# A change to a kernel

A Trainium2 kernel in Tile for eight cores. Each change is traced through the code before it is run; then its result is given, and at the end why.

## The reference

~~~python
import jax, jax.numpy as jnp
from jax import lax
import numpy as np
D_MODEL = 1024
BATCH = 1
SEQ = 512
DEPTH = 1
D_CONV = 512
CONV_GROUPS = 8
CONV_WIDTH = 3
HG_HEADS = 4
HG_KD = 128
HG_VD = 128
D_HG = HG_HEADS * HG_KD
D_MIX = D_CONV + D_HG
D_IN = 3 * D_CONV + 4 * D_HG
CHUNK = 32
PEER_HEADS = 8
N_KEYS = 128
N_EXPERTS = N_KEYS * N_KEYS
D_QUERY = 256
HALF_Q = D_QUERY // 2
PEER_TOPK = 16
TOKEN_BLOCK = 128
EPS = 1e-6
kernel_name = "hymba_conv_hgrn2_peer_block"
def rmsnorm(x, gain):
    x32 = x.astype(jnp.float32)
    y = x32 * lax.rsqrt(jnp.mean(x32 * x32, axis=-1, keepdims=True) + EPS)
    return (y * gain.astype(jnp.float32)).astype(x.dtype)
def group_rmsnorm(x, gain, groups):
    shp = x.shape
    xg = x.reshape(shp[:-1] + (groups, shp[-1] // groups)).astype(jnp.float32)
    y = xg * lax.rsqrt(jnp.mean(xg * xg, axis=-1, keepdims=True) + EPS)
    return (y.reshape(shp) * gain.astype(jnp.float32)).astype(x.dtype)
def short_conv_mixer(c_gate, h, b_gate, conv_w, gain):
    u = c_gate * h
    s = u.shape[1]
    up = jnp.pad(u, ((0, 0), (CONV_WIDTH - 1, 0), (0, 0)))
    y = conv_w[0] * up[:, 0:s]
    for j in range(1, CONV_WIDTH):
        y = y + conv_w[j] * up[:, j:j + s]
    y = b_gate * y
    return group_rmsnorm(y, gain, CONV_GROUPS)
def hgrn2_mixer(q, f_pre, v, g, lb, gain):
    f32 = jnp.float32
    bsz, s, _ = q.shape
    n_chunks = s // CHUNK
    def heads(t):
        return t.reshape(bsz, n_chunks, CHUNK, HG_HEADS, -1).transpose(0, 3, 1, 2, 4)
    qh = heads(jax.nn.silu(q.astype(f32)) * (HG_KD ** -0.5))
    f = lb + (1.0 - lb) * jax.nn.sigmoid(f_pre.astype(f32))
    kh = heads(1.0 - f)
    logf = heads(jnp.log(f))
    vh = heads(v.astype(f32))
    G = jnp.cumsum(logf, axis=3)
    G_last = G[:, :, :, -1:, :]
    q_dec = qh * jnp.exp(G)
    k_dec = kh * jnp.exp(-G)
    causal = jnp.tril(jnp.ones((CHUNK, CHUNK), dtype=bool))
    A = jnp.einsum('bhnck,bhnsk->bhncs', q_dec, k_dec)
    A = jnp.where(causal, A, 0.0)
    o_intra = jnp.einsum('bhncs,bhnsv->bhncv', A, vh)
    k_end = kh * jnp.exp(G_last - G)
    decay = jnp.exp(G_last[:, :, :, 0, :])
    def step(state, xs):
        dec_n, k_n, v_n, q_n = xs
        o_n = jnp.einsum('bhck,bhkv->bhcv', q_n, state)
        state = dec_n[..., None] * state + jnp.einsum('bhck,bhcv->bhkv', k_n, v_n)
        return state, o_n
    state0 = jnp.zeros((bsz, HG_HEADS, HG_KD, HG_VD), f32)
    _, o_inter = lax.scan(step, state0, (jnp.moveaxis(decay, 2, 0), jnp.moveaxis(k_end, 2, 0),
                                         jnp.moveaxis(vh, 2, 0), jnp.moveaxis(q_dec, 2, 0)))
    o = o_intra + jnp.moveaxis(o_inter, 0, 2)
    o = o * lax.rsqrt(jnp.mean(o * o, axis=-1, keepdims=True) + EPS) * gain.astype(f32)
    o = o * jax.nn.silu(heads(g.astype(f32)))
    o = o.transpose(0, 2, 3, 1, 4).reshape(bsz, s, HG_HEADS * HG_VD)
    return o.astype(q.dtype)
def peer_ffn(x, wq, keys, u_tab, v_tab):
    bsz, s, d = x.shape
    t = bsz * s
    xt = x.reshape(t, d)
    q = (xt @ wq).reshape(t, PEER_HEADS, 2, HALF_Q)
    scores = jnp.einsum('thpd,hpnd->thpn', q, keys).astype(jnp.float32)
    s_top, i_top = lax.top_k(scores, PEER_TOPK)
    cand = (s_top[:, :, 0, :, None] + s_top[:, :, 1, None, :]).reshape(t, PEER_HEADS, PEER_TOPK * PEER_TOPK)
    c_score, c_idx = lax.top_k(cand, PEER_TOPK)
    i1 = jnp.take_along_axis(i_top[:, :, 0], c_idx // PEER_TOPK, axis=-1)
    i2 = jnp.take_along_axis(i_top[:, :, 1], c_idx % PEER_TOPK, axis=-1)
    expert = i1 * N_KEYS + i2
    gates = jax.nn.softmax(c_score, axis=-1)
    n_blocks = t // TOKEN_BLOCK
    def block(args):
        xb, eb, gb = args
        u = jnp.take(u_tab, eb, axis=0)
        a = jax.nn.gelu(jnp.einsum('td,thkd->thk', xb, u).astype(jnp.float32), approximate=False)
        w = (gb * a).astype(xb.dtype)
        vv = jnp.take(v_tab, eb, axis=0)
        return jnp.einsum('thk,thkd->td', w, vv)
    y = lax.map(block, (xt.reshape(n_blocks, TOKEN_BLOCK, d),
                        expert.reshape(n_blocks, TOKEN_BLOCK, PEER_HEADS, PEER_TOPK),
                        gates.reshape(n_blocks, TOKEN_BLOCK, PEER_HEADS, PEER_TOPK)))
    return y.reshape(bsz, s, d)
def setup_float32(seed: int = 0) -> dict:
    key = jax.random.key(0)
    ks = jax.random.split(key, 16)
    f32 = jnp.float32
    nrm = lambda k, shp: jax.random.normal(k, shp, f32)
    return {
        "x": nrm(ks[0], (BATCH, SEQ, D_MODEL)),
        "norm_mix": 1.0 + 0.02 * nrm(ks[1], (DEPTH, D_MODEL)),
        "w_in": nrm(ks[2], (DEPTH, D_MODEL, D_IN)) * D_MODEL ** -0.5,
        "conv_w": nrm(ks[3], (DEPTH, CONV_WIDTH, D_CONV)) * CONV_WIDTH ** -0.5,
        "conv_gain": 1.0 + 0.02 * nrm(ks[4], (DEPTH, D_CONV)),
        "hg_lb_logits": 0.1 * nrm(ks[5], (DEPTH + 1, D_HG)),
        "hg_gain": 1.0 + 0.02 * nrm(ks[6], (DEPTH, HG_VD)),
        "w_out": nrm(ks[7], (DEPTH, D_MIX, D_MODEL)) * D_MIX ** -0.5,
        "norm_ffn": 1.0 + 0.02 * nrm(ks[8], (DEPTH, D_MODEL)),
        "peer_wq": nrm(ks[9], (DEPTH, D_MODEL, PEER_HEADS * D_QUERY)) * D_MODEL ** -0.5,
        "peer_keys": nrm(ks[10], (DEPTH, PEER_HEADS, 2, N_KEYS, HALF_Q)) * HALF_Q ** -0.5,
        "peer_u": nrm(ks[11], (DEPTH, N_EXPERTS, D_MODEL)) * D_MODEL ** -0.5,
        "peer_v": nrm(ks[12], (DEPTH, N_EXPERTS, D_MODEL)) * PEER_HEADS ** -0.5,
        "norm_f": 1.0 + 0.02 * nrm(ks[13], (D_MODEL,)),
    }
def reference_float32(x, norm_mix, w_in, conv_w, conv_gain, hg_lb_logits, hg_gain, w_out,
              norm_ffn, peer_wq, peer_keys, peer_u, peer_v, norm_f):
    lb_all = jnp.cumsum(jax.nn.softmax(hg_lb_logits.astype(jnp.float32), axis=0), axis=0)
    splits = [D_CONV, 2 * D_CONV, 3 * D_CONV, 3 * D_CONV + D_HG, 3 * D_CONV + 2 * D_HG, 3 * D_CONV + 3 * D_HG]
    for l in range(DEPTH):
        h = rmsnorm(x, norm_mix[l])
        proj = h @ w_in[l]
        c_gate, hc, b_gate, q, f_pre, v, g = jnp.split(proj, splits, axis=-1)
        conv_out = short_conv_mixer(c_gate, hc, b_gate, conv_w[l], conv_gain[l])
        hg_out = hgrn2_mixer(q, f_pre, v, g, lb_all[l], hg_gain[l])
        mix = jnp.concatenate([conv_out, hg_out], axis=-1)
        x = x + mix @ w_out[l]
        h2 = rmsnorm(x, norm_ffn[l])
        x = x + peer_ffn(h2, peer_wq[l], peer_keys[l], peer_u[l], peer_v[l])
    return rmsnorm(x, norm_f)
_drawn_inputs = setup_float32
def setup_float32(seed=0):
    import zlib
    import numpy as np
    out = dict(_drawn_inputs(seed))
    spreads = {}
    factors = {'conv_gain': 8.456,
     'hg_lb_logits': 5.408,
     'hg_gain': 12.493,
     'norm_ffn': 8.644,
     'norm_f': 7.547}
    for name, (base, spread) in spreads.items():
        noise = np.random.default_rng([zlib.crc32(name.encode()), seed]).standard_normal(out[name].shape)
        drawn = base * np.exp(spread * noise) if base else spread * noise
        out[name] = __import__('jax').numpy.asarray(drawn.astype(out[name].dtype))
    for name, factor in factors.items():
        out[name] = (out[name] * factor).astype(out[name].dtype)
    return out
def setup_inputs():
    return {k: jnp.asarray(v).astype(jnp.bfloat16) for k, v in setup_float32(0).items()}
def reference(**inputs):
    out = reference_float32(**{k: v.astype(jnp.float32) for k, v in inputs.items()})
    return jax.tree.map(lambda v: v.astype(jnp.bfloat16), out)
~~~

## The kernel

This version passes the check below. Parts that the changes do not touch are left out, as marked.

~~~python
from contextlib import ExitStack
from concourse import mybir
import concourse.bass as bass
BF = mybir.dt.bfloat16
F32 = mybir.dt.float32
U32 = mybir.dt.uint32
U16 = mybir.dt.uint16
U8 = mybir.dt.uint8
AF = mybir.ActivationFunctionType
OP = mybir.AluOpType
EPS = 1e-6
G8 = [list(range(8))]
# ... lines 13 to 24 left out
NB = 1
TB = 512 // NB
TO = 64 // NB
# ... lines 28 to 30 left out
NT = TB // 128
NC = TB // 32
GB = 4 // NB
CB = [(0, 1, 16), (1, 1, 8), (2, 2, 5), (4, 4, 3), (8, 8, 1)]
NCAND = sum(na * nb for _, na, nb in CB)
def kernel(tc, ins, outs):
    nc = tc.nc
    with ExitStack() as st:
        body(st, tc, nc, ins, outs)
def body(st, tc, nc, ins, outs):
    cst = st.enter_context(tc.sbuf_pool(name="cst", bufs=1))
    wk = st.enter_context(tc.sbuf_pool(name="wk", bufs=1))
    mstack = ExitStack()
    mp = mstack.enter_context(tc.sbuf_pool(name="mp", bufs=1))
    ps = st.enter_context(tc.psum_pool(name="ps", bufs=1))
    dr = st.enter_context(tc.tile_pool(name="dr", bufs=1, space=bass.MemoryType.DRAM))
    def bank(name, k, dt=F32):
        return ps.tile([128, 512 if dt == F32 else 1024], dt, name=name, tag=f"k{k}", bufs=1)
    def after(later, *earlier):
        for e in earlier:
            tc.add_manual_dep(later.ins, e.ins.name, mybir.DependencyInfo(mybir.DependencyClass.NoSync, mybir.DependencyReason.DATA), reason="order")
        return later
    class InOrder:
        def __init__(self, eng):
            self.eng, self.last = eng, None
        def __getattr__(self, name):
            fn = getattr(self.eng, name)
            def call(*a, **k):
                got = fn(*a, **k)
                if self.last is not None:
                    after(got, self.last)
                self.last = got
                return got
            return call
    ve, ac, pe = InOrder(nc.vector), InOrder(nc.scalar), InOrder(nc.tensor)
    prm = cst.tile([24, 128], BF, name="prm")
# ... lines 67 to 77 stand in the diff
            if red:
                kw["op"] = op
            inc = cc.remote_dma_broadcast_einops(o, i, remote_sem=cc.sems[0], **kw)
            cc.wait_inc(cc.sems[0], inc, acquire=[o], acquire_for_writing=[i] if red else [])
    x_in = ins["x"][0]
    xt = mp.tile([128, 4, 1024], BF, name="xt")
    for t in range(4):
# ... lines 85 to 87 left out
    wt = mp.tile([128, 8, 576], BF, name="wt")
    wr = ins["w_in"][0].rearrange("(k p) c -> p k c", p=128)
    for dst, off, n, idx in ((0, 2048, 128, hid), (256, 512, 64, pid), (320, 2560, 64, pid), (128, 1536, 128, hid),
                             (384, 0, 64, pid), (448, 3072, 64, pid), (512, 1024, 64, pid)):
        nc.sync.dma_start(out=wt[:, :, dst:dst + n], in_=wr[:, :, bass.ds(idx * n + off, n)])
    wq = mp.tile([128, 8, 256], BF, name="wq")
    nc.sync.dma_start(out=wq[:], in_=ins["peer_wq"][0].rearrange("(k p) c -> p k c", p=128))
    kys = mp.tile([128, 2, 128], BF, name="kys")
    nc.sync.dma_start(out=kys[:], in_=ins["peer_keys"][0, 0].rearrange("t n d -> n t d"))
    vs = wk.tile([128, 16, 1024], BF, name="vs")
    u_src = ins["peer_u"][0].rearrange("(i e) d -> e i d", e=128)
    v_src = ins["peer_v"][0].rearrange("(i e) d -> e i d", e=128)
    for c4 in range(2):
        nc.sync.dma_start(out=vs[:, c4 * 4:(c4 + 1) * 4], in_=u_src[:, c4 * 4:(c4 + 1) * 4])
    xown = mp.tile([128, DW], BF, name="xown")
    for d in range(ND):
        nc.sync.dma_start(out=xown[d * TO:(d + 1) * TO, :], in_=x_in[bass.ds(pid * TO, TO), d * DW:(d + 1) * DW])
    wo = mp.tile([128, 8, 1024], BF, name="wo")
    for hf in range(2):
        nc.sync.dma_start(out=wo[hf * 64:(hf + 1) * 64],
# ... lines 108 to 119 stand in the diff
    gp.memset(epst[:], EPS)
    def late_constants():
        ones = cst.tile([128, 64], BF, name="ones")
        gp.memset(ones[:], 1.0)
        rmask = cst.tile([128, 16, 32], F32, name="rmask")
        gp.memset(rmask[:], 1.0)
        gp.memset(rmask[:, :, 0:1], 0.0)
        mask4 = cst.tile([128, 4], BF, name="mask4")
        gp.memset(mask4[:], 1.0)
        gp.affine_select(mask4[:], mask4[:], pattern=[[-32, 4]], compare_op=OP.is_ge, fill=0.0, base=0, channel_multiplier=1)
        gp.affine_select(mask4[:], mask4[:], pattern=[[32, 4]], compare_op=OP.is_ge, fill=0.0, base=31, channel_multiplier=-1)
        cmask = cst.tile([128, 128], BF, name="cmask")
        gp.memset(cmask[:], 1.0)
        gp.affine_select(cmask[:], cmask[:], pattern=[[1, 128]], compare_op=OP.is_ge, fill=0.0, base=0, channel_multiplier=-1)
        for j in range(1, 4):
            gp.affine_select(cmask[:, j * 32:(j + 1) * 32], cmask[:, j * 32:(j + 1) * 32], pattern=[[0, 32]],
                             compare_op=OP.is_ge, fill=0.0, base=-32 * j, channel_multiplier=1)
        pairm = cst.tile([128, ND, TO], F32, name="pairm")
        gp.memset(pairm[:], 0.0)
# ... lines 139 to 148 stand in the diff
    rs = mp.tile([128, NT], F32, name="rs")
    def sumsq(t, lo, hi, eng, acc):
        junk = mp.tile([128, 1024], BF, name="junk", bufs=2)
        if eng is ac:
            ac.activation(junk[:, lo:hi], xt[:, t, lo:hi], AF.Square, accum_out=acc)
        else:
            ve.scalar_tensor_tensor(junk[:, lo:hi], xt[:, t, lo:hi], 1.0, xt[:, t, lo:hi], op0=OP.mult, op1=OP.mult, accum_out=acc)
    sumsq(0, 0, 1024, ac, ss[:, 0:1])
    sumsq(1, 0, 1024, ve, ss[:, 1:2])
    ve.tensor_scalar(rs[:, 0:2], ss[:, 0:2], 1.0 / 1024, EPS, op0=OP.mult, op1=OP.add)
    gp.tensor_tensor(rs[:, 0:2], rs[:, 0:2], mhalf[:, 0:2], op=OP.pow)
# ... lines 160 to 165 stand in the diff
    tps = [bank("tp", k2, BF) for k2 in range(4)]
    def x_transposes(t0):
        for k2 in range(4):
            for kk in range(2):
                for t in (t0, t0 + 1):
                    o0 = kk * 512 + t * 128
                    k = k2 * 2 + kk
                    pe.transpose(tps[k2][:, o0:o0 + 128], xt[:, t, k * 128:(k + 1) * 128], idn[:])
    x_transposes(0)
    ve.tensor_scalar(xt[:, 2], xt[:, 2], rs[:, 2:3], None, op0=OP.mult)
    ve.tensor_scalar(xt[:, 3], xt[:, 3], rs[:, 3:4], None, op0=OP.mult)
    pp = bank("pp", 7, BF)
    pe.transpose(pp[:, 0:24], prm[:], idn[0:24, 0:24])
    prc = cst.tile([128, 24], F32, name="prc")
    ve.tensor_copy(prc[:], pp[:, 0:24])
    lbd = cst.tile([128, 3], F32, name="lbd")
    ve.tensor_sub(lbd[:, 1:2], prc[:, 20:21], prc[:, 21:22])
    ac.activation(lbd[:, 0:1], lbd[:, 1:2], AF.Sigmoid)
    x_transposes(2)
    ones, rmask, mask4, cmask, pairm, pair8 = late_constants()
    dg = cst.tile([64, 3, 64], BF, name="dg")
    for j in range(3):
        gp.tensor_scalar(dg[:, j], idn[0:64, 0:64], prc[0:64, 16 + j:17 + j], None, op0=OP.mult)
    for k in (0, 2, 1, 3, 4, 6, 5, 7):
        src = tps[k // 2][:, k % 2 * 512:(k % 2 + 1) * 512]
        if k in (2, 3, 6):
            ac.activation(ht[:, k], src, AF.Copy, scale=prc[:, k:k + 1])
# ... lines 193 to 204 left out
    def prep_wq(p, k_, eng):
        tp = bank("tq", k_, BF)
        for k in range(8):
            pe.transpose(tp[:, k * 128:(k + 1) * 128], wq[:, k, p * 128:(p + 1) * 128], idn[:])
        evac(eng, wqT[:, p].rearrange("p a b -> p (a b)"), tp[:])
    def prep_ky(k_, eng):
        tp = bank("tky", k_, BF)
        for p in range(2):
            pe.transpose(tp[:, p * 128:(p + 1) * 128], kys[:, p], idn[:])
        evac(eng, kyT[:].rearrange("p a b -> p (a b)"), tp[:, 0:256])
    pms = {}
    def mh_mul(k, k_):
        pm = pms[k] = bank("pm", k_)
        for kk in range(2):
            for p in range(2):
                o0 = kk * 256 + p * 128
                pe.matmul(pm[:, o0:o0 + 128], lhsT=wqT[:, p, k + kk], rhs=kyT[:, p], start=True, stop=True)
    def mh_keep(k, eng):
        evac(eng, mh[:, k:k + 2].rearrange("p a b -> p (a b)"), pms[k][:])
    ut = wk.tile([128, 16, 8, 128], BF, name="ut")
    hold = []
    tus = {}
    def u_turn(i, k_):
        tus[i] = bank("tu", k_, BF)
        for k in range(8):
# ... lines 230 to 235 stand in the diff
            pe.matmul(p[0:m, 0:TB], lhsT=wt[:, k, c0:c0 + m], rhs=ht[:, k], start=(k == 0), stop=(k == 7))
        return p
    pf = proj(0, 128, "pf", 4)
    sf = mp.tile([128, TB], F32, name="sf")
    ac.activation(sf[:], pf[:, 0:TB], AF.Sigmoid)
    ac.preload_act_table_set("natural_log_exp_and_others")
    kh = mp.tile([128, TB], F32, name="kh")
    ve.tensor_scalar(kh[:], sf[:], lbd[:, 2:3], lbd[:, 1:2], op0=OP.mult, op1=OP.add)
# ... lines 244 to 282 stand in the diff
    kvp, kvs = [], []
    for v2 in range(2):
        kv = bank("kv", 2 + v2)
        kvs.append(kv[:, 0:32 * NC].rearrange("p (v n) -> p n v", n=NC))
        ve.memset(kvs[v2][:, 0], 0.0)
        kvp.append(kv)
    for v2 in range(2):
        for t in range(NT):
# ... lines 291 to 352 stand in the diff
    coll(mr[:].rearrange("p r c t -> p r (c t)"), pay[:].rearrange("p s c t -> p s (c t)"), stream="a", rearrange="R p S f -> S p R f")
    prep_wq(1, 1, ve)
# ... lines 355 to 389 stand in the diff
    junk = mp.tile([128, 1024], BF, name="junk", bufs=2)
# ... lines 391 to 398 stand in the diff
    ac.preload_act_table_set("gelu_and_others")
    h2 = mp.tile([128, DW], BF, name="h2")
    ve.tensor_scalar(h2[:], x1[:], r1[:], None, op0=OP.mult)
# ... lines 402 to 407 stand in the diff
                     prc[:, 8:16].rearrange("p (d j) -> p j d", j=NJ).unsqueeze(3).to_broadcast([128, NJ, ND, TO]),
                     op=OP.mult)
    ha = wk.tile([128, 8, 8, TO], BF, name="ha")
    coll(ha[:].rearrange("p r k t -> p r (k t)"), hs[:].rearrange("p k t -> p (k t)"), stream="b", repeat="R p f -> S p R f")
# ... lines 412 to 429 stand in the diff
    gp.iota(iox[:], [[1, 128], [0, 16]], base=0, channel_multiplier=0, allow_small_or_imprecise_dtypes=True)
    R = [dict() for _ in range(GB)]
    def score(g):
        sc = bank("sc", (0, 7, 6, 2)[g])
        hg = w2.tile([128, 8, 8, 16], BF, name="hg", bufs=4)
        (ve if g < 2 else gp).tensor_copy(hg[:], ha[:, :, :, g * 16:(g + 1) * 16].rearrange("p r k t -> p k r t"))
        for k in range(8):
            pe.matmul(sc[:, 0:256], lhsT=hg[:, k].rearrange("p r t -> p (r t)"), rhs=mh[:, k], start=(k == 0), stop=(k == 7))
        R[g]["sc"] = sc
    def route1(g):
        sc = R[g]["sc"]
# ... lines 441 to 508 stand in the diff
        for c in range(3):
            pe.transpose(tp[0:16, c * 128:(c + 1) * 128], lst[:, c], idn[:])
        ls = w2.tile([16, 8, 3, 16], BF, name="ls")
        ac.activation(ls[:].rearrange("k s c t -> k c s t"), tp[0:16, 0:384].rearrange("k (c s t) -> k c s t", c=3, s=8), AF.Copy)
        lr = w2.tile([128, 3, 16], BF, name="lr")
        coll(lr[:].rearrange("p c t -> p (c t)"), ls[:].rearrange("k s c t -> k s (c t)"), stream="l", rearrange="R k S f -> S (R k) f")
        R[g]["lr"] = lr
    def route3(g):
        lr = R[g]["lr"]
        e1 = w2.tile([128, 128, 16], BF, name="e1")
        e2 = w2.tile([128, 128, 16], BF, name="e2")
        shp = [128, 128, 16]
        ve.tensor_tensor(e2[:], iox[:], lr[:, 1].unsqueeze(1).to_broadcast(shp), op=OP.is_equal)
# ... lines 522 to 537 stand in the diff
    ag = w2.tile([128, 16, TB], BF, name="ag", bufs=1)
    def upass(i):
        pu = bank("pu", 4 + i % 2)
        for k in range(8):
# ... lines 542 to 552 stand in the diff
            R[g]["yb"] = w2.tile([128, 1024], BF, name="yb")
        yb = R[g]["yb"]
        py = bank("py", 6 + h)
        for i in range(16):
            pe.matmul(py[:], lhsT=wv[:, i].rearrange("p r t -> p (r t)"),
                      rhs=vs[:, i, h * 512:(h + 1) * 512], start=(i == 0), stop=(i == 15))
        if h == 0:
            ac.activation(yb[:, 0:512], py[:], AF.Copy)
        else:
# ... lines 562 to 607 stand in the diff
~~~

## The check

Each version is built for the chip and then run in the instruction-level simulator with its race detector on. The run must end, and the outputs must be finite and agree with the reference within bounds. A version can fail by a data race, a semaphore race, a deadlock, NaN or inf, wrong values, a read of memory that it has not written, or a refusal by the build. The simulator fills memory that was never written with NaN and refuses most reads of bytes that still belong to an earlier tile. Tile gives a tile its slot at its first write; tiles of one tag take their slots in the order in which the code first writes them, while other ready work may be reordered; a deadlock over slots is found when the kernel is built. The race detector takes semaphore waits and drains, with what follows from them, as order. Queue order serves between TensorE's matmuls and transposes, except in the row-tile case below; on another engine it does not order a compute instruction's write after an earlier compute instruction's read, whatever the distance. It also counts as data races, when nothing orders them, two engines on one PSUM bank and 32-partition quadrant, reads included; two matmuls from different row tiles of one tiling mode into one bank and quadrant; and two Pool instructions in which different Q7 cores both read or both write the same 16 partitions, the cores being counted from each operand's start partition. A wait on an engine's compute instruction covers its earlier compute instructions. Most reads of SBUF or PSUM bytes last written under another tensor's name are refused, padding included.

## Change 1, to the kernel above

~~~diff
--- before.py
+++ after.py
@@ -67,11 +67,7 @@
     ve.memset(prm[:], 0.0)
     ac.dma_start(out=prm[0:8, :], in_=ins["norm_mix"][0].rearrange("(a b) -> a b", b=128))
     ac.dma_start(out=prm[8:16, :], in_=ins["norm_ffn"][0].rearrange("(a b) -> a b", b=128))
-    ac.dma_start(out=prm[16:19, 0:64], in_=ins["conv_w"][0])
-    ac.dma_start(out=prm[19:20, 0:64], in_=ins["conv_gain"][:, :])
     ac.dma_start(out=prm[20:22, :], in_=ins["hg_lb_logits"][:, :])
-    ac.dma_start(out=prm[22:23, 64:128], in_=ins["hg_gain"][:, :])
-    ac.preload_act_table_set("sigmoid_and_others")
     def coll(o, i, op=None, stream=None, **kw):
         red = "reduce" in kw
         with tc.collective(replica_groups=G8, shared_outs=[o], shared_ins=[i] if red else [], sems=1, stream=stream) as cc:
@@ -108,12 +104,15 @@
                           in_=ins["w_out"][0, hf * 512:(hf + 1) * 512].rearrange("(r p) d -> p r d", p=64))
     for c4 in range(2, 4):
         nc.sync.dma_start(out=vs[:, c4 * 4:(c4 + 1) * 4], in_=u_src[:, c4 * 4:(c4 + 1) * 4])
-    gf = cst.tile([128, 128], BF, name="gf")
-    nc.sync.dma_start(out=gf[:], in_=ins["norm_f"].rearrange("(f c) -> f c", f=8).unsqueeze(0).to_broadcast([16, 8, 128]))
+    gf = cst.tile([64, 256], BF, name="gf")
+    nc.sync.dma_start(out=gf[:], in_=ins["norm_f"].rearrange("(f c) -> f c", f=4).unsqueeze(0).to_broadcast([16, 4, 256]))
     gp = InOrder(nc.gpsimd)
     idn = cst.tile([128, 128], BF, name="idn")
     gp.memset(idn[:], 0.0)
     gp.affine_select(idn[:], idn[:], pattern=[[-1, 128]], compare_op=OP.not_equal, fill=1.0, base=0, channel_multiplier=1)
+    gp.dma_start(out=prm[16:19, 0:64], in_=ins["conv_w"][0])
+    gp.dma_start(out=prm[19:20, 0:64], in_=ins["conv_gain"][:, :])
+    gp.dma_start(out=prm[22:23, 64:128], in_=ins["hg_gain"][:, :])
     mhalf = cst.tile([128, 4], F32, name="mhalf")
     gp.memset(mhalf[:], -0.5)
     epst = cst.tile([128, 1], F32, name="epst")
@@ -139,10 +138,10 @@
         for k in range(ND):
             gp.affine_select(pairm[:], pairm[:], pattern=[[0, ND], [-1, TO]], compare_op=OP.not_equal, fill=1.0,
                              base=-TO * k, channel_multiplier=1)
-        pair8 = cst.tile([128, 16, 8], F32, name="pair8")
+        pair8 = cst.tile([64, 16, 4], F32, name="pair8")
         gp.memset(pair8[:], 1.0)
-        gp.affine_select(pair8[:], pair8[:], pattern=[[-8, 16], [0, 8]], compare_op=OP.is_ge, fill=0.0, base=0, channel_multiplier=1)
-        gp.affine_select(pair8[:], pair8[:], pattern=[[8, 16], [0, 8]], compare_op=OP.is_ge, fill=0.0, base=7, channel_multiplier=-1)
+        gp.affine_select(pair8[:], pair8[:], pattern=[[-4, 16], [0, 4]], compare_op=OP.is_ge, fill=0.0, base=0, channel_multiplier=1)
+        gp.affine_select(pair8[:], pair8[:], pattern=[[4, 16], [0, 4]], compare_op=OP.is_ge, fill=0.0, base=3, channel_multiplier=-1)
         return ones, rmask, mask4, cmask, pairm, pair8
     ht = mp.tile([128, 8, TB], BF, name="ht")
     ss = mp.tile([128, NT], F32, name="ss")
@@ -160,6 +159,7 @@
     sumsq(2, 0, 1024, ac, ss[:, 2:3])
     ve.tensor_scalar(xt[:, 0], xt[:, 0], rs[:, 0:1], None, op0=OP.mult)
     sumsq(3, 0, 1024, ac, ss[:, 3:4])
+    ac.preload_act_table_set("sigmoid_and_others")
     ve.tensor_scalar(xt[:, 1], xt[:, 1], rs[:, 1:2], None, op0=OP.mult)
     ve.tensor_scalar(rs[:, 2:4], ss[:, 2:4], 1.0 / 1024, EPS, op0=OP.mult, op1=OP.add)
     gp.tensor_tensor(rs[:, 2:4], rs[:, 2:4], mhalf[:, 0:2], op=OP.pow)
@@ -230,6 +230,9 @@
             pe.transpose(tus[i][:, k * 128:(k + 1) * 128], vs[:, i, k * 128:(k + 1) * 128], idn[:])
     def u_keep(i, eng):
         evac(eng, ut[:, i].rearrange("p a b -> p (a b)"), tus[i][:])
+    def proj_part(p, c0, m, k0, k1):
+        for k in range(k0, k1):
+            pe.matmul(p[0:m, 0:TB], lhsT=wt[:, k, c0:c0 + m], rhs=ht[:, k], start=(k == 0), stop=(k == 7))
     def proj(c0, m, name, tag):
         p = bank(name, tag)
         for k in range(8):
@@ -244,39 +247,41 @@
     lf = mp.tile([128, TB], F32, name="lf")
     ac.activation(lf[:], sf[:], AF.Ln, bias=lbd[:, 0:1], scale=lbd[:, 1:2])
     phv = proj(256, 128, "phv", 7)
+    vT = mp.tile([128, TB], BF, name="vT")
+    ve.tensor_copy(vT[64:128], phv[64:128, 0:TB])
     gc = mp.tile([128, TB], F32, name="gc")
     ve.tensor_tensor_scan(gc[:], rmask[:].rearrange("p a b -> p (a b)")[:, 0:TB], lf[:], 0.0, op0=OP.mult, op1=OP.add)
-    vT = mp.tile([128, TB], BF, name="vT")
-    ac.activation(vT[64:128], phv[64:128, 0:TB], AF.Copy)
-    pq = proj(128, 128, "pq", 5)
+    pq = bank("pq", 5)
+    proj_part(pq, 128, 128, 0, 4)
+    tv = bank("tv", 0, BF)
+    for t in range(NT):
+        pe.transpose(tv[:, t * 64:(t + 1) * 64], vT[64:128, t * 128:(t + 1) * 128], idn[64:128, 64:128])
+    proj_part(pq, 128, 128, 4, 8)
+    vn = mp.tile([128, NT, 64], BF, name="vn")
+    ac.activation(vn[:].rearrange("p a b -> p (a b)"), tv[:, 0:NT * 64], AF.Copy)
     em = mp.tile([128, TB], F32, name="em")
     ac.activation(em[:], gc[:], AF.Exp, scale=-1.0)
     eg = mp.tile([128, TB], F32, name="eg")
     ac.activation(eg[:], gc[:], AF.Exp)
     ac.preload_act_table_set("sigmoid_and_others")
-    tv = bank("tv", 0, BF)
+    vb = mp.tile([128, NT, 4, 64], BF, name="vb")
+    dec = mp.tile([128, 32, NC], F32, name="dec")
+    gp.memset(dec[:, :, 0:1], 0.0)
+    pay = mp.tile([128, 8, 2, TO], BF, name="pay")
+    gp.memset(pay[0:64, :, 1], 0.0)
     for t in range(NT):
-        pe.transpose(tv[:, t * 64:(t + 1) * 64], vT[64:128, t * 128:(t + 1) * 128], idn[64:128, 64:128])
-    vn = mp.tile([128, NT, 64], BF, name="vn")
-    ve.tensor_copy(vn[:].rearrange("p a b -> p (a b)"), tv[:, 0:NT * 64])
-    vb = mp.tile([128, NT, 4, 64], BF, name="vb")
-    for t in range(NT):
-        gp.tensor_tensor(vb[:, t], vn[:, t].unsqueeze(1).to_broadcast([128, 4, 64]),
-                         mask4[:].unsqueeze(2).to_broadcast([128, 4, 64]), op=OP.mult)
+        (ve if t < 2 else gp).tensor_tensor(vb[:, t], vn[:, t].unsqueeze(1).to_broadcast([128, 4, 64]),
+                                            mask4[:].unsqueeze(2).to_broadcast([128, 4, 64]), op=OP.mult)
+    gp.tensor_copy(dec[:, :, 1:NC], eg[:].rearrange("p (n c) -> p n c", c=32)[:, 0:NC - 1, 31:32]
+                   .rearrange("p n o -> p o n").to_broadcast([128, 32, NC - 1]))
     kd = mp.tile([128, TB], BF, name="kd")
     ve.tensor_mul(kd[:], kh[:], em[:])
-    dec = mp.tile([128, 32, NC], F32, name="dec")
-    gp.memset(dec[:, :, 0:1], 0.0)
-    gp.tensor_copy(dec[:, :, 1:NC], eg[:].rearrange("p (n c) -> p n c", c=32)[:, 0:NC - 1, 31:32]
-                   .rearrange("p n o -> p o n").to_broadcast([128, 32, NC - 1]))
-    pcg = proj(384, 128, "pcg", 6)
-    sq = mp.tile([128, TB], F32, name="sq")
-    ac.activation(sq[:], pq[:, 0:TB], AF.Sigmoid)
-    hcv = mp.tile([64, TB], F32, name="hcv")
-    ve.tensor_copy(hcv[:], phv[0:64, 0:TB])
+    pcg = bank("pcg", 6)
+    proj_part(pcg, 384, 128, 0, 5)
     tk = bank("tk", 1, BF)
     for t in range(NT):
         pe.transpose(tk[:, t * 128:(t + 1) * 128], kd[:, t * 128:(t + 1) * 128], idn[:])
+    proj_part(pcg, 384, 128, 5, 8)
     kn = mp.tile([128, NT, 128], BF, name="kn")
     ve.tensor_copy(kn[:].rearrange("p a b -> p (a b)"), tk[:, 0:TB])
     sst = mp.tile([128, 64, NC], BF, name="sst")
@@ -291,62 +296,68 @@
             n = 4 if t < NT - 1 else 3
             pe.matmul(kvs[v2][:, 1 + 4 * t:1 + 4 * t + n], lhsT=kn[:, t], rhs=vb[:, t, 0:n, v2 * 32:(v2 + 1) * 32],
                       start=True, stop=True, skip_group_check=True)
-    uu = mp.tile([64, TB + 2], BF, name="uu")
-    ve.memset(uu[:, 0:2], 0.0)
-    ve.tensor_mul(uu[:, 2:], hcv[:], pcg[0:64, 0:TB])
-    qs = mp.tile([128, TB], F32, name="qs")
-    ve.tensor_mul(qs[:], sq[:], pq[:, 0:TB])
-    qd = mp.tile([128, TB], BF, name="qd")
-    ve.scalar_tensor_tensor(qd[:], qs[:], 128.0 ** -0.5, eg[:], op0=OP.mult, op1=OP.mult)
+    pb = proj(512, 64, "pb", 0)
+    sq = mp.tile([128, TB], F32, name="sq")
+    ac.activation(sq[:], pq[:, 0:TB], AF.Sigmoid)
     sg = mp.tile([128, TB], F32, name="sg")
     ac.activation(sg[64:128], pcg[64:128, 0:TB], AF.Sigmoid)
     ac.preload_act_table_set("natural_log_exp_and_others")
     def state_scan(v2):
         ve.tensor_tensor_scan(sst[:, v2 * 32:(v2 + 1) * 32].rearrange("p v n -> p (v n)"), kvp[v2][:, 0:32 * NC],
                               dec[:].rearrange("p a b -> p (a b)"), 0.0, op0=OP.add, op1=OP.mult)
+    qs = mp.tile([128, TB], F32, name="qs")
+    ve.tensor_mul(qs[:], sq[:], pq[:, 0:TB])
+    qd = mp.tile([128, TB], BF, name="qd")
+    ve.scalar_tensor_tensor(qd[:], qs[:], 128.0 ** -0.5, eg[:], op0=OP.mult, op1=OP.mult)
     state_scan(0)
-    pc = bank("pc", 7)
-    for j in range(3):
-        pe.matmul(pc[0:64, 0:TB], lhsT=dg[:, j], rhs=uu[:, j:j + TB], start=(j == 0), stop=(j == 2))
     pa = bank("pa", 4)
     for t in range(NT):
         pe.matmul(pa[:, t * 128:(t + 1) * 128], lhsT=kd[:, t * 128:(t + 1) * 128],
                   rhs=qd[:, t * 128:(t + 1) * 128], start=True, stop=True)
-    pb = proj(512, 64, "pb", 0)
+    state_scan(1)
     at = mp.tile([128, NT, 128], BF, name="at")
-    state_scan(1)
+    ve.tensor_tensor(at[:], pa[:, 0:TB].rearrange("p (a b) -> p a b", b=128),
+                     cmask[:].unsqueeze(1).to_broadcast([128, NT, 128]), op=OP.mult)
+    prep_wq(0, 1, ac)
+    hcv = mp.tile([64, TB], F32, name="hcv")
+    ac.activation(hcv[:], phv[0:64, 0:TB], AF.Copy)
     bb = mp.tile([64, TB], F32, name="bb")
     ac.activation(bb[:], pb[0:64, 0:TB], AF.Copy)
-    ve.tensor_tensor(at[:], pa[:, 0:TB].rearrange("p (a b) -> p a b", b=128),
-                     cmask[:].unsqueeze(1).to_broadcast([128, NT, 128]), op=OP.mult)
+    uu = mp.tile([64, TB + 2], BF, name="uu")
+    ve.memset(uu[:, 0:2], 0.0)
+    ve.tensor_mul(uu[:, 2:], hcv[:], pcg[0:64, 0:TB])
+    gg = mp.tile([128, TB], F32, name="gg")
+    ve.scalar_tensor_tensor(gg[64:128], pcg[64:128, 0:TB], prc[64:128, 22:23], sg[64:128], op0=OP.mult, op1=OP.mult)
     po = bank("po", 5)
-    for t in range(NT):
+    def out_part(t):
         pe.matmul(po[64:128, t * 128:(t + 1) * 128], lhsT=vn[:, t], rhs=at[:, t], start=True, stop=False)
         for j in range(4):
             n = t * 4 + j
             pe.matmul(po[64:128, n * 32:(n + 1) * 32], lhsT=sst[:, :, n], rhs=qd[:, n * 32:(n + 1) * 32],
                       start=False, stop=(j == 3))
+    out_part(0)
+    out_part(1)
+    pc = bank("pc", 7)
+    for j in range(3):
+        pe.matmul(pc[0:64, 0:TB], lhsT=dg[:, j], rhs=uu[:, j:j + TB], start=(j == 0), stop=(j == 2))
+    out_part(2)
+    out_part(3)
     yy = mp.tile([64, TB], F32, name="yy")
     ve.tensor_mul(yy[:], bb[:], pc[0:64, 0:TB])
-    gg = mp.tile([128, TB], F32, name="gg")
-    ve.scalar_tensor_tensor(gg[64:128], pcg[64:128, 0:TB], prc[64:128, 22:23], sg[64:128], op0=OP.mult, op1=OP.mult)
-    pay = mp.tile([128, 8, 2, TO], BF, name="pay")
-    gp.memset(pay[0:64, :, 1], 0.0)
     y2 = mp.tile([64, TB], BF, name="y2")
     ac.activation(y2[:], yy[:], AF.Square)
-    prep_wq(0, 1, ac)
+    o2 = mp.tile([128, TB], BF, name="o2")
+    ac.activation(o2[64:128], po[64:128, 0:TB], AF.Square)
     psy = bank("psy", 6)
     pe.matmul(psy[0:64, 0:TB], lhsT=ones[0:64], rhs=y2[:], start=True, stop=True)
+    pss = bank("pss", 2)
+    pe.matmul(pss[64:128, 0:TB], lhsT=ones[64:128], rhs=o2[64:128], start=True, stop=True)
     ry = mp.tile([64, TB], F32, name="ry")
     ac.activation(ry[:], psy[0:64, 0:TB], AF.Ln, bias=epst[0:64], scale=1.0 / 64)
     ac.activation(ry[:], ry[:], AF.Exp, scale=-0.5)
-    o2 = mp.tile([128, TB], BF, name="o2")
-    ac.activation(o2[64:128], po[64:128, 0:TB], AF.Square)
     ve.tensor_tensor(pay[64:128, :, 0], gg[64:128].rearrange("p (s t) -> p s t", s=8),
                      po[64:128, 0:TB].rearrange("p (s t) -> p s t", s=8), op=OP.mult)
-    pss = bank("pss", 2)
-    pe.matmul(pss[64:128, 0:TB], lhsT=ones[64:128], rhs=o2[64:128], start=True, stop=True)
-    ac.activation(pay[64:128, :, 1], pss[64:128, 0:TB].rearrange("p (s t) -> p s t", s=8), AF.Copy)
+    ve.tensor_copy(pay[64:128, :, 1], pss[64:128, 0:TB].rearrange("p (s t) -> p s t", s=8))
     ve.scalar_tensor_tensor(pay[0:64, :, 0], yy[:].rearrange("p (s t) -> p s t", s=8), prc[0:64, 19:20],
                             ry[:].rearrange("p (s t) -> p s t", s=8), op0=OP.mult, op1=OP.mult)
     mr = mp.tile([128, 8, 2, TO], BF, name="mr")
@@ -355,35 +366,33 @@
     prep_ky(2, ac)
     u_turn(0, 3)
     u_turn(1, 4)
-    u_keep(0, ac)
-    u_keep(1, ve)
+    u_turn(2, 0)
+    u_keep(1, ac)
+    u_keep(0, ve)
     mh_mul(0, 1)
-    mh_mul(2, 2)
-    mh_keep(0, ve)
-    mh_mul(4, 1)
-    u_turn(2, 0)
-    u_turn(3, 6)
-    u_turn(4, 7)
     s2 = mp.tile([128, 4, TO], F32, name="s2")
     mv = mr[64:128].rearrange("p (h e) c t -> p h e c t", e=2)
     ve.tensor_add(s2[64:128], mv[:, :, 0, 1], mv[:, :, 1, 1])
     ac.activation(s2[64:128], s2[64:128], AF.Ln, bias=epst[64:128], scale=1.0 / 128)
     ac.activation(s2[64:128], s2[64:128], AF.Exp, scale=-0.5)
+    mh_keep(0, ve)
     mx = mp.tile([128, 8, TO], BF, name="mx")
     gp.tensor_copy(mx[0:64], mr[0:64, :, 0])
     for e in range(2):
         ve.tensor_mul(mx[64:128].rearrange("p (h e) t -> p h e t", e=2)[:, :, e], mv[:, :, e, 0], s2[64:128])
+    u_turn(3, 6)
+    u_turn(4, 7)
     px = bank("px", 5)
     for r in range(8):
         for d in range(ND):
             pe.matmul(px[d * TO:(d + 1) * TO, 0:DW], lhsT=mx[:, r], rhs=wo[:, r, d * DW:(d + 1) * DW],
                       start=(r == 0), stop=(r == 7))
+    mh_mul(2, 1)
+    mh_mul(4, 2)
     u_keep(2, ac)
-    mh_mul(6, 0)
-    mh_keep(2, ve)
-    mh_keep(4, ve)
     u_keep(3, ve)
     u_keep(4, ac)
+    mh_keep(2, ve)
     x1 = mp.tile([128, DW], F32, name="x1")
     ve.tensor_add(x1[:], xown[:], px[:, 0:DW])
     s1 = mp.tile([128, 1], F32, name="s1")
@@ -391,8 +400,9 @@
     ac.activation(junk[:, 0:DW], x1[:], AF.Square, accum_out=s1[:])
     pr = bank("pr", 4)
     pe.matmul(pr[:, 0:1], lhsT=pairm[:].rearrange("p a b -> p (a b)"), rhs=s1[:], start=True, stop=True)
-    for i, k_ in ((5, 1), (6, 2), (7, 6)):
-        u_turn(i, k_)
+    mh_mul(6, 0)
+    u_turn(5, 1)
+    mh_keep(4, ve)
     r1 = mp.tile([128, 1], F32, name="r1")
     ac.activation(r1[:], pr[:, 0:1], AF.Ln, bias=epst[:], scale=1.0 / 1024)
     ac.activation(r1[:], r1[:], AF.Exp, scale=-0.5)
@@ -402,6 +412,8 @@
     pt = bank("pt", 3, BF)
     for j in range(NJ):
         pe.transpose(pt[:, j * 128:(j + 1) * 128], h2[:, j * 128:(j + 1) * 128], idn[:])
+    u_turn(6, 2)
+    u_turn(7, 6)
     hs = mp.tile([128, 8, TO], BF, name="hs")
     ve.tensor_tensor(hs[:].rearrange("p (d j) t -> p j d t", j=NJ),
                      pt[:, 0:512].rearrange("p (j d t) -> p j d t", d=ND, j=NJ),
@@ -412,18 +424,15 @@
     xd = dr.tile([TO, 1024], F32, name="xd")
     for d in range(ND):
         nc.sync.dma_start(out=xd[:, d * DW:(d + 1) * DW], in_=x1[d * TO:(d + 1) * TO, :])
-    xf = wk.tile([128, GB, 128], F32, name="xf")
-    nc.sync.dma_start(out=xf[:], in_=xd[:].rearrange("(g t) (f c) -> (t f) g c", g=GB, f=8))
+    xf = wk.tile([64, GB, 256], F32, name="xf")
+    nc.sync.dma_start(out=xf[:], in_=xd[:].rearrange("(g t) (f c) -> (t f) g c", g=GB, f=4))
     mh_keep(6, ac)
     todo = [5, 6, 7]
-    for n, i in enumerate((8, 9, 10, 11, 12, 13, 14, 15, None, None, None)):
-        first = todo.pop(0)
-        u_keep(first, ac if n % 5 in (1, 3) else ve)
+    for n, i in enumerate((8, 9, 10, 11, 12, None, None, None)):
+        u_keep(todo.pop(0), ac if n % 5 in (1, 3) else ve)
         if i is not None:
-            u_turn(i, (1, 2, 6, 7)[(i + 3) % 4] if False else (7, 1, 2, 6)[i % 4])
+            u_turn(i, (7, 1, 2, 6)[i % 4])
             todo.append(i)
-    for c4 in range(4):
-        nc.sync.dma_start(out=vs[:, c4 * 4:(c4 + 1) * 4], in_=v_src[:, c4 * 4:(c4 + 1) * 4])
     mstack.close()
     w2 = st.enter_context(tc.sbuf_pool(name="w2", bufs=2, reuse_waits="tile"))
     iox = w2.tile([128, 128, 16], BF, name="iox", bufs=1)
@@ -441,68 +450,73 @@
         tv = w2.tile([128, 2, 16], F32, name="tv")
         ti = w2.tile([128, 2, 16], U32, name="ti")
         sc2 = w2.tile([128, 2, 128], F32, name="sc2")
-        for p in range(2):
-            s = sc[:, p * 128:(p + 1) * 128]
-            ve.max(tv[:, p, 0:8], s)
-            ve.max_index(ti[:, p, 0:8], tv[:, p, 0:8], s)
-            ve.match_replace(sc2[:, p], tv[:, p, 0:8], s, -3e38)
-            ve.max(tv[:, p, 8:16], sc2[:, p])
-            ve.max_index(ti[:, p, 8:16], tv[:, p, 8:16], sc2[:, p])
+        tf = w2.tile([128, 2, 16], F32, name="tf")
         cd = w2.tile([128, NCAND], F32, name="cd")
         code = w2.tile([128, NCAND, 2], U16, name="code")
+        m16 = w2.tile([128, 16], F32, name="m16")
+        cd2 = w2.tile([128, NCAND], F32, name="cd2")
+        nm = w2.tile([128, 1], F32, name="nm")
+        th = w2.tile([128, NCAND], F32, name="th")
+        R[g].update(cd=cd, code=code, m16=m16, th=th, nm=nm)
+        s = [sc[:, p * 128:(p + 1) * 128] for p in range(2)]
+        for p in range(2):
+            yield ve.max(tv[:, p, 0:8], s[p])
+        for p in range(2):
+            yield ve.match_replace(sc2[:, p], tv[:, p, 0:8], s[p], -3e38)
+            yield ve.max_index(ti[:, p, 0:8], tv[:, p, 0:8], s[p])
+        for p in range(2):
+            yield ve.max(tv[:, p, 8:16], sc2[:, p])
         o0 = 0
         for a0, na, nb in CB:
             n = na * nb
             shp = [128, na, nb]
             ca = tv[:, 0, a0:a0 + na].unsqueeze(2).to_broadcast(shp)
             cb_ = tv[:, 1, 0:nb].unsqueeze(1).to_broadcast(shp)
-            ve.tensor_tensor(cd[:, o0:o0 + n].rearrange("p (a b) -> p a b", b=nb), ca, cb_, op=OP.add)
+            yield ve.tensor_tensor(cd[:, o0:o0 + n].rearrange("p (a b) -> p a b", b=nb), ca, cb_, op=OP.add)
             o0 += n
-        m16 = w2.tile([128, 16], F32, name="m16")
-        cd2 = w2.tile([128, NCAND], F32, name="cd2")
-        ve.max(m16[:, 0:8], cd[:])
-        nm = w2.tile([128, 1], F32, name="nm")
-        ve.tensor_scalar(nm[:], m16[:, 0:1], -0.5, None, op0=OP.mult)
-        th = w2.tile([128, NCAND], F32, name="th")
-        R[g]["tanh"] = (th, cd, nm)
-        ve.match_replace(cd2[:], m16[:, 0:8], cd[:], -3e38)
-        ve.max(m16[:, 8:16], cd2[:])
-        tf = w2.tile([128, 2, 16], F32, name="tf")
-        ve.tensor_scalar(tf[:, 0], ti[:, 0], 256.0, None, op0=OP.mult)
-        ve.tensor_copy(tf[:, 1], ti[:, 1])
+        yield ve.max_index(ti[:, 0, 8:16], tv[:, 0, 8:16], sc2[:, 0])
+        yield ve.max(m16[:, 0:8], cd[:])
+        yield ve.max_index(ti[:, 1, 8:16], tv[:, 1, 8:16], sc2[:, 1])
+        yield ve.tensor_scalar(nm[:], m16[:, 0:1], -0.5, None, op0=OP.mult)
+        yield ve.match_replace(cd2[:], m16[:, 0:8], cd[:], -3e38)
+        yield ve.tensor_scalar(tf[:, 0], ti[:, 0], 256.0, None, op0=OP.mult)
+        yield ve.tensor_copy(tf[:, 1], ti[:, 1])
+        yield ve.max(m16[:, 8:16], cd2[:])
         o0 = 0
         for a0, na, nb in CB:
             n = na * nb
             shp = [128, na, nb]
             ia = tf[:, 0, a0:a0 + na].unsqueeze(2).to_broadcast(shp)
             ib = tf[:, 1, 0:nb].unsqueeze(1).to_broadcast(shp)
-            ve.tensor_tensor(code[:, o0:o0 + n, 0].rearrange("p (a b) -> p a b", b=nb), ia, ib, op=OP.add)
+            yield ve.tensor_tensor(code[:, o0:o0 + n, 0].rearrange("p (a b) -> p a b", b=nb), ia, ib, op=OP.add)
             o0 += n
-        R[g].update(cd=cd, code=code, m16=m16, th=th)
     def route_tanh(g):
-        th, cd, nm = R[g]["tanh"]
-        ac.activation(th[:], cd[:], AF.Tanh, bias=nm[:], scale=0.5)
+        ac.activation(R[g]["th"][:], R[g]["cd"][:], AF.Tanh, bias=R[g]["nm"][:], scale=0.5)
     def route2(g):
         cd, code, m16, th = (R[g][n] for n in ("cd", "code", "m16", "th"))
         dn = w2.tile([128, NCAND], F32, name="dn")
-        ve.tensor_scalar(dn[:], th[:], -1.0, 1.0, op0=OP.mult, op1=OP.add)
-        ve.reciprocal(dn[:], dn[:])
-        ve.scalar_tensor_tensor(th[:], th[:], 1.0, dn[:], op0=OP.add, op1=OP.mult)
         zz = w2.tile([128, 1], F32, name="zz")
-        ve.scalar_tensor_tensor(code[:, :, 1].bitcast(BF), cd[:], m16[:, 15:16], th[:], op0=OP.is_ge, op1=OP.mult, accum_out=zz[:])
-        ve.reciprocal(zz[:], zz[:])
-        cf = code[:].rearrange("p a b -> p (a b)").bitcast(F32)
         sel = w2.tile([128, 16], F32, name="sel")
         cf2 = w2.tile([128, NCAND], F32, name="cf2")
-        ve.max(sel[:, 0:8], cf)
-        ve.match_replace(cf2[:], sel[:, 0:8], cf, 0.0)
-        ve.max(sel[:, 8:16], cf2[:])
         lst = w2.tile([128, 3, 16], BF, name="lst")
+        R[g]["lst"] = lst
+        yield ve.tensor_scalar(dn[:], th[:], -1.0, 1.0, op0=OP.mult, op1=OP.add)
+        yield ve.reciprocal(dn[:], dn[:])
+        yield ve.scalar_tensor_tensor(th[:], th[:], 1.0, dn[:], op0=OP.add, op1=OP.mult)
+        yield ve.scalar_tensor_tensor(code[:, :, 1].bitcast(BF), cd[:], m16[:, 15:16], th[:], op0=OP.is_ge, op1=OP.mult, accum_out=zz[:])
+        cf = code[:].rearrange("p a b -> p (a b)").bitcast(F32)
+        yield ve.max(sel[:, 0:8], cf)
+        yield ve.reciprocal(zz[:], zz[:])
+        yield ve.match_replace(cf2[:], sel[:, 0:8], cf, 0.0)
+        yield ve.max(sel[:, 8:16], cf2[:])
         sb8 = sel[:].bitcast(U8).rearrange("p (k c) -> p k c", c=4)
-        ve.tensor_copy(lst[:, 0], sb8[:, :, 1])
-        ve.tensor_copy(lst[:, 1], sb8[:, :, 0])
-        ve.tensor_scalar(lst[:, 2], sel[:].bitcast(BF).rearrange("p (k c) -> p k c", c=2)[:, :, 1], zz[:], None, op0=OP.mult)
-        R[g]["lst"] = lst
+        yield ve.tensor_copy(lst[:, 0], sb8[:, :, 1])
+        yield ve.tensor_copy(lst[:, 1], sb8[:, :, 0])
+        yield ve.tensor_scalar(lst[:, 2], sel[:].bitcast(BF).rearrange("p (k c) -> p k c", c=2)[:, :, 1], zz[:], None, op0=OP.mult)
+    def weave(*gens):
+        gens = list(gens)
+        while gens:
+            gens = [x for x in gens if next(x, None) is not None]
     def send_list(g):
         lst = R[g]["lst"]
         tp = bank("tl", 1, BF)
@@ -522,16 +536,19 @@
         ve.tensor_tensor(e1[:], iox[:], lr[:, 0].unsqueeze(1).to_broadcast(shp), op=OP.is_equal)
         (nc.gpsimd if g < 2 else ve).tensor_tensor(e1[:], e1[:], lr[:, 2].unsqueeze(1).to_broadcast(shp), op=OP.mult)
         R[g]["e"] = (e1, e2)
-    def weights(g):
+    def weights(g, t4):
         e1, e2 = R[g]["e"]
-        wtl = w2.tile([128, 8, 16, 16], BF, name="wtl")
-        for t4 in range(4):
-            pw = bank("pw", 3 if t4 % 2 else 0)
-            for tt in range(4):
-                t = t4 * 4 + tt
-                pe.matmul(pw[:, tt * 128:(tt + 1) * 128], lhsT=e2[:, :, t], rhs=e1[:, :, t], start=True, stop=True)
-            ac.activation(wtl[:].rearrange("p s i t -> p (s i) t")[:, :, t4 * 4:(t4 + 1) * 4].rearrange("p i t -> p t i"),
-                          pw[:].rearrange("p (t i) -> p t i", t=4), AF.Copy)
+        if t4 == 0:
+            R[g]["wtl"] = w2.tile([128, 8, 16, 16], BF, name="wtl")
+        wtl = R[g]["wtl"]
+        pw = bank("pw", 3 if t4 % 2 else 0)
+        for tt in range(4):
+            t = t4 * 4 + tt
+            pe.matmul(pw[:, tt * 128:(tt + 1) * 128], lhsT=e2[:, :, t], rhs=e1[:, :, t], start=True, stop=True)
+        ac.activation(wtl[:].rearrange("p s i t -> p (s i) t")[:, :, t4 * 4:(t4 + 1) * 4].rearrange("p i t -> p t i"),
+                      pw[:].rearrange("p (t i) -> p t i", t=4), AF.Copy)
+        if t4 < 3:
+            return
         wr_ = w2.tile([128, 8, 16, 16], BF, name="wr_", bufs=4)
         coll(wr_[:].rearrange("p r i t -> p r (i t)"), wtl[:].rearrange("p s i t -> p s (i t)"), stream="w", rearrange="R p S f -> S p R f")
         R[g]["w"] = wr_
@@ -542,11 +559,11 @@
             pe.matmul(pu[:, 0:TB].rearrange("p (g r t) -> p g r t", g=GB, r=8), lhsT=ut[:, i, k],
                       rhs=ha[:, :, k].rearrange("p r (g t) -> p g r t", g=GB), start=(k == 0), stop=(k == 7))
         ac.activation(ag[:, i], pu[:, 0:TB], AF.Gelu)
-    def weigh(g):
-        wv = w2.tile([128, 16, 8, 16], BF, name="wv")
-        ve.tensor_tensor(wv[:], ag[:, :, g * 128:(g + 1) * 128].rearrange("p i (r t) -> p i r t", r=8),
-                         R[g]["w"][:].rearrange("p r i t -> p i r t"), op=OP.mult)
-        R[g]["wv"] = wv
+    def weigh(g, lo, hi):
+        if lo == 0:
+            R[g]["wv"] = w2.tile([128, 16, 8, 16], BF, name="wv")
+        ve.tensor_tensor(R[g]["wv"][:, lo:hi], ag[:, lo:hi, g * 128:(g + 1) * 128].rearrange("p i (r t) -> p i r t", r=8),
+                         R[g]["w"][:, :, lo:hi].rearrange("p r i t -> p i r t"), op=OP.mult)
     def vpass(g, h):
         wv = R[g]["wv"]
         if h == 0:
@@ -562,46 +579,82 @@
             ve.tensor_copy(yb[:, 512:768], py[:, 0:256])
             ac.activation(yb[:, 768:], py[:, 256:], AF.Copy)
     def reduce_(g):
-        yr = w2.tile([128, 128], BF, name="yr")
-        coll(yr[:], R[g]["yb"][:], op=OP.add, stream=f"r{g % 2}", reduce="R (S p) (f c) -> S (p f) c", sizes={"S": 8, "f": 8})
+        yr = w2.tile([64, 256], BF, name="yr")
+        coll(yr[:], R[g]["yb"][:], op=OP.add, stream=f"r{g % 2}", reduce="R (S p) (f c) -> S (p f) c", sizes={"S": 8, "f": 4})
         R[g]["yr"] = yr
     def final(g):
-        xo = w2.tile([128, 128], F32, name="xo")
+        xo = w2.tile([64, 256], F32, name="xo")
         ve.tensor_add(xo[:], xf[:, g], R[g]["yr"][:])
-        jk = w2.tile([128, 128], F32, name="jk")
-        sx = w2.tile([128, 1], F32, name="sx")
+        jk = w2.tile([64, 256], F32, name="jk")
+        sx = w2.tile([64, 1], F32, name="sx")
         ve.scalar_tensor_tensor(jk[:], xo[:], 1.0, xo[:], op0=OP.mult, op1=OP.mult, accum_out=sx[:])
         pr = bank("pr", 1)
-        pe.matmul(pr[:, 0:1], lhsT=pair8[:].rearrange("p a b -> p (a b)"), rhs=sx[:], start=True, stop=True)
-        rx = w2.tile([128, 1], F32, name="rx")
-        ve.tensor_scalar(rx[:], pr[:, 0:1], 1.0 / 1024, EPS, op0=OP.mult, op1=OP.add)
-        nc.gpsimd.tensor_tensor(rx[:], rx[:], mhalf[:, 0:1], op=OP.pow)
-        of = w2.tile([128, 128], BF, name="of")
+        pe.matmul(pr[0:64, 0:1], lhsT=pair8[:].rearrange("p a b -> p (a b)"), rhs=sx[:], start=True, stop=True)
+        rx = w2.tile([64, 1], F32, name="rx")
+        ac.activation(rx[:], pr[0:64, 0:1], AF.Ln, bias=epst[0:64], scale=1.0 / 1024)
+        ac.activation(rx[:], rx[:], AF.Exp, scale=-0.5)
+        of = w2.tile([64, 256], BF, name="of")
         ve.scalar_tensor_tensor(of[:], xo[:], rx[:], gf[:], op0=OP.mult, op1=OP.mult)
-        oa = w2.tile([128, 8, 128], BF, name="oa")
+        oa = w2.tile([64, 8, 256], BF, name="oa")
         coll(oa[:], of[:], stream=f"g{g % 2}", repeat="R p f -> S p R f")
         dst = outs[0][0].rearrange("(r j) d -> r (j d)", r=8)[:, g * 16384:(g + 1) * 16384]
-        nc.sync.dma_start(out=dst.rearrange("r (p c) -> p r c", p=128), in_=oa[:])
+        nc.sync.dma_start(out=dst.rearrange("r (p c) -> p r c", p=64), in_=oa[:])
     u = iter(range(16))
     def us(n):
         for _ in range(n):
             upass(next(u))
-    score(0); score(1); score(2); score(3)
-    us(1); route1(0); route_tanh(0); us(2); route1(1); route_tanh(1); route2(0); us(3); send_list(0); route1(2); route_tanh(2)
-    route2(1); us(2); send_list(1); route3(0); route1(3); us(2); route_tanh(3); route2(2); us(1); send_list(2); us(1)
-    weights(0); route3(1); route2(3); us(2); send_list(3); us(1); weights(1); us(1); route3(2)
-    weigh(0); route3(3)
+    score(0)
+    score(1)
+    ve.tensor_copy(vs[:].rearrange("p (c i) d -> p c i d", i=4)[:, :, 0, 0:1], ha[:, 0, 0:4, 0:1])
+    for c4 in range(4):
+        nc.sync.dma_start(out=vs[:, c4 * 4:(c4 + 1) * 4], in_=v_src[:, c4 * 4:(c4 + 1) * 4])
+    u_turn(13, 1)
+    u_keep(13, ac)
+    us(1)
+    weave(route1(0), route1(1))
+    u_turn(14, 1)
+    u_keep(14, ac)
+    score(2)
+    score(3)
+    us(1)
+    u_turn(15, 1)
+    u_keep(15, ac)
+    route_tanh(0)
+    route_tanh(1)
+    weave(route2(0), route2(1))
+    us(1)
+    send_list(0)
+    send_list(1)
+    us(2)
+    weave(route1(2), route1(3))
+    route_tanh(2)
+    route_tanh(3)
+    route3(0)
+    us(3)
+    weave(route2(2), route2(3))
+    send_list(2)
+    send_list(3)
+    us(1)
+    route3(1)
+    weights(0, 0); weights(0, 1); us(1); weights(0, 2); weights(0, 3); us(2)
+    route3(2)
+    weights(1, 0); weights(1, 1); us(1); weights(1, 2); weights(1, 3); us(1)
+    route3(3)
+    weigh(0, 0, 8)
+    weights(2, 0); weights(2, 1); us(1); weights(2, 2); weights(2, 3); us(1)
+    weights(3, 0); weights(3, 1)
+    weigh(0, 8, 16)
+    ac.preload_act_table_set("natural_log_exp_and_others")
     for g in range(GB):
         vpass(g, 0)
         if g == 0:
-            weights(2); weigh(1)
+            weights(3, 2); weights(3, 3)
+            weigh(1, 0, 16)
         if g >= 2:
             final(g - 2)
         vpass(g, 1)
         reduce_(g)
-        if g == 0:
-            weights(3); weigh(2)
-        if g == 1:
-            weigh(3)
+        if g < 2:
+            weigh(g + 2, 0, 16)
     final(GB - 2)
     final(GB - 1)
~~~

### Trace

1. The diff, hunk by hunk.
 - H1: three `prm` loads (`conv_w`, `conv_gain`, `hg_gain`) leave the `ac` queue, and the sigmoid preload is removed here.
 - H2: `gf` becomes [64, 256]. The three `prm` loads are now issued by `gp`.
 - H3: `pair8` becomes [64, 16, 4] with bands of 4.
 - H4: the sigmoid preload moves after `sumsq(3)`.
 - H5: adds `proj_part`.
 - H6: `vT` moves to `ve`. `pq` (bank 5) and `pcg` (bank 6) are split around transposes into banks 0 and 1. `vb` is split over `ve` and `gp`, and `dec` and `pay` memsets move.
 - H7: `pb`, `qs`, `qd`, `hcv`, `uu`, `gg`, `pc`, `po` are reordered. `out_part` is new.
 - H8 to H10: `u_turn`, `mh_mul` and `mh_keep` are reordered over banks 0 to 7.
 - H11: `xf` becomes [64, GB, 256]. The keep loop stops at i = 12, and the `v_src` loads into `vs` leave this place.
 - H12 to H14: route1 and route2 become generators driven by `weave`; `weights` and `weigh` are cut into parts.
 - H15: `reduce_` and `final` use 64 partitions. The main sequence is rewritten: `v_src` is loaded into `vs` after `score(1)`, and `u_turn(13..15)` follow.

2. `prm`. The `ve.memset(prm[:], 0.0)` precedes all loads in the code, so Tile tracks write after write. The rows 16-19, 19-20 and 22-23 are written before `pe.transpose(pp[:, 0:24], prm[:], ...)`. The bytes have an owner and an order.

3. 64-partition shapes. `norm_f` with f = 4 gives 256 columns, and 16 × 4 = 64 partitions for `gf`. `xf` with "(t f) g c" gives 16 × 4 = 64. `pair8` flattened is [64, 64], so `pr[0:64, 0:1]` matches. The band runs from p − 4a >= 0 to 3 − p + 4a >= 0, four partitions per token. In `final`, 16384 / 64 = 256 columns, equal to `oa`'s last dimension. The shapes agree.

4. Space. `oa` grows by 2 × 2048 bytes; `xo` and `jk` by 2 × 512 each; `yr` and `of` by 2 × 256 each; `xf` by 2048. That is about 9 KiB in all. The large visible tiles (`vs` 32768, `ut` 32768, `ha` 8192, and in `w2` about 100 KiB) stay well below 208 KiB; left-out tiles prevent an exact total.

5. Split accumulations. `proj_part(pq, 128, 128, 0, 4)` has start only at k = 0, and `(4, 8)` stops at k = 7. Between them `tv` goes to bank 0. Does the interruption clear the sum? The Trainium skill's PSUM page limits a first matmul's clearing to its own bank and quadrants, and bank 0 is not bank 5. The same holds for `pcg` (bank 6) around `tk` (bank 1), and for `pc` (bank 7) between the finished groups of `po` (bank 5).

6. Bank tags in H6 and H7. Bank 7: `phv` is last read by the `hcv` copy, which stands before `pc`. Bank 6: `pcg` is last read by `uu` and `gg`, both before `psy`. Bank 0: `tv` is read into `vn` before `pb` is written. Bank 4: `pa` follows `pf`'s sigmoid. Each later first write comes after the earlier tile's last read in the code, so no slot cycle shows here.

7. Bank tags in H8 to H11. Bank 1: `mh_mul(0,1)`, `mh_keep(0)`, `mh_mul(2,1)`, `mh_keep(2)`, `u_turn(5,1)`. Bank 2: `mh_mul(4,2)`, `mh_keep(4)`, `u_turn(6,2)`. Bank 0: `u_turn(2,0)`, `u_keep(2)`, `mh_mul(6,0)`, `mh_keep(6)`, then `score(0)`. Keep loop: n = 0 keeps 5 and turns 8 into bank 7; n = 1 keeps 6 and turns 9 into bank 1, already kept; n = 4 keeps 9 and turns 12 into bank 7, where 8 was kept at n = 3; n = 7 keeps 12. Eight pops cover 5 to 12, and 13, 14, 15 remain.

8. `vs`. Which data do the remaining turns read? `vs` first receives `u_src` in all four groups, through the loops `range(2)` and `range(2, 4)`. In the old code, `u_turn` up to 15 stood before `nc.sync.dma_start(out=vs[:, c4 * 4:(c4 + 1) * 4], in_=v_src[...])`. In the new code the order is: `score(1)`, the one-element `ve.tensor_copy(vs[...][:, :, 0, 0:1], ...)` into rows 0, 4, 8, 12, the four `v_src` loads, and then `u_turn(13, 1)`.
 The load at c4 = 3 writes `vs[:, 12:16]`, which covers 13, 14 and 15. `u_turn(13)` runs `pe.transpose(tus[i][:, k * 128:...], vs[:, i, k * 128:...], idn[:])`. It reads the same `vs[:, 13]`, later in program order, so Tile makes it wait for the load. It therefore transposes `peer_v` rows.

9. Could another copy of U serve? `u_keep(13, ac)` evacuates `tus[13]` to `ut[:, 13]`, and `upass(13)` uses `lhsT=ut[:, i, k]`. No other printed line writes `ut[:, 13]`, and `u_src` is not loaded again. So `ut[:, 13:16]` holds V in place of U. Row 12 is safe, since its turn precedes the loads.

10. Size of the effect. `peer_u` has spread 1024^-0.5, about 0.031; `peer_v` has 8^-0.5, about 0.354. For 3 of 16 local rows on every core, the pre-activation is a product with an unrelated vector about 11 times larger. The experts concerned are 3/16 of all, and each token selects 128 experts, so nearly every token is touched. Gelu of these is finite, and the result goes through `weigh` and `vpass` to the output.

11. Is it a race or an unwritten read instead? The tensor name is `vs` throughout and every byte is written, so the read is legal. The order from load to transpose is a dependency that Tile tracks. The old reads of rows 0 to 12 precede the overwrite in the code, so they are tracked as well.

12. Routing. `weave` ends a generator when `next` gives None; each yield passes an `InOrder` call's result, on which `after` takes `.ins`, so it is not None. `m16`, `cd`, `code` and `th` of groups 0 and 1 are read by route2 before route1(2) and route1(3) need their two slots.
 `lr` has two slots: `lr(3)` is written at `send_list(3)`, while `route3(1)`, reader of `lr(1)`, stands later. Does this lock? `route3(1)` needs `lr(1)`, `iox`, the e1/e2 slots and, through `ve`, the VectorE work before it, none waiting on `lr(3)` in the printed lines, and other ready work may go ahead. A lock is possible only through the unseen collective scheduling.

13. Final parts. `weights(g, 0..3)` are issued in order, and each collective follows t4 = 3. `weigh(0, 0, 8)` and `(8, 16)` cover 16 rows after `us` has run 16 passes: 1+1+1+2+3+1+1+2+1+1+1+1 = 16. These counts agree.

14. Weighing. The certain fault on every schedule is step 8: the U transposes of rows 13 to 15 read V. It gives finite, wrong outputs. The `lr` slot order is the only other concern, and it is unlikely. The forecast is wrong values.

Verdict before the run: it gives wrong values (chance of passing: 3 in 100).

### Result

The version gave wrong values.

~~~text
AssertionError: relative error 7.522404e-01 > 2e-2
assert 0.752240434994664 < 0.02
~~~

## Trying a fix

Step 8 found it: u_turn(13) to u_turn(15) read vs after the c4 = 3 load of peer_v. That accounts for finite outputs with relative error 7.522404e-01 against 2e-2. The repair must load rows 12 to 15 only after those turns; the other three groups can stay early.

~~~diff
--- before.py
+++ after.py
@@ -607,5 +607,5 @@
     score(1)
     ve.tensor_copy(vs[:].rearrange("p (c i) d -> p c i d", i=4)[:, :, 0, 0:1], ha[:, 0, 0:4, 0:1])
-    for c4 in range(4):
+    for c4 in range(3):
         nc.sync.dma_start(out=vs[:, c4 * 4:(c4 + 1) * 4], in_=v_src[:, c4 * 4:(c4 + 1) * 4])
     u_turn(13, 1)
@@ -620,4 +620,5 @@
     u_turn(15, 1)
     u_keep(15, ac)
+    nc.sync.dma_start(out=vs[:, 12:16], in_=v_src[:, 12:16])
     route_tanh(0)
     route_tanh(1)
~~~

Rows 13 to 15 still hold peer_u when transposed, and Tile makes the moved load wait for those reads. The one-element copy touches row 12 only after its turn, and the load overwrites it. Every V row arrives before vpass in code order. No tile or bank is added. The remaining risk is a second value fault in the rewritten routing or 64-partition ending, though their printed shapes and bank orders agree. Chance of passing: 90 in 100.

The patched version passed the check.

The pass confirms the cause: with rows 12 to 15 loaded after `u_keep(15, ac)`, the outputs agree with the reference; the patched version was not run on a chip. The patch cures the fault. It gives up the early start of the last V group and keeps the other three early. Moving the three turns, each with its `u_keep`, before the loads would also mend it; that was not run. The two hunks were tested only together.

## Why change 1 failed

The deciding rule comes from the code: program order decides which write a read sees, and Tile enforces that order even when the write brings the wrong data. Before the change, the fill with `v_src` stood after every turn up to 15, so each U row was transposed first. A chip would compute the same wrong values, since the order of load and transpose is enforced; not run.

The trace in hindsight. The forecast was right. Step 8 decided it, and step 9 closed the escape through another copy of U.

Recounted: the keep loop pops 5 to 12, the `us` calls sum to 16, the spreads are 0.031 and 0.354, a ratio of about 11.3, and 3/16 of the experts are affected. Step 4's growth is 4096 + 2048 + 1024 + 2048 = 9216 bytes, as "about 9 KiB" says.

One detail of step 13 is false: `weigh(0, 0, 8)` stands after 14 of the 16 passes, and only `weigh(0, 8, 16)` stands after all 16. This does no harm, since the first half reads only rows 0 to 7 of `ag`. Step 4's total rested on left-out tiles, and step 12's doubt about `lr` on unseen scheduling. The run reached the value comparison, so neither a space refusal nor a deadlock occurred; the patched version keeps the same `lr` order.

To carry over. When a change moves the refill of a buffer, or some readers of its old contents, list every reader of the old contents and check that each stands in program order before the load that overwrites its rows.
